# A change to a kernel

A Trainium2 kernel in raw Bass. Each change is traced through the code before it is run; then its result is given, and at the end why.

## The inputs

From the reference program:

~~~python
D_MODEL = 1024
BATCH = 1
SEQ = 512
DEPTH = 2
DEC_BATCH = 8
DEC_SEQ = 8
PAST_LEN = 512
PAGE_SIZE = 128
N_HEADS = 16
HEAD_DIM = D_MODEL // N_HEADS
N_A_LAYERS = DEPTH // 2
N_B_LAYERS = DEPTH - N_A_LAYERS
CONV_A_WIDTH = 31
FFN_CONV_WIDTH = 3
D_FF = ((8 * D_MODEL // 3 + 255) // 256) * 256
Q_BLOCK = 128
EPS = 1e-6
SB_BIAS_INIT = -7.0
kernel_name = 'yoco_conformer_stickbreak_decoder_step'
_drawn_inputs = setup_inputs
def setup_inputs(seed: int = 0) -> dict:
    key = jax.random.key(seed)
    ks = iter(jax.random.split(key, 40))
    def nrm(shape, scale):
        return jax.random.normal(next(ks), shape, jnp.float32) * scale
    def gain(shape):
        return 1.0 + nrm(shape, 0.05)
    n_pages = PAST_LEN // PAGE_SIZE
    n_used = DEC_BATCH * n_pages
    n_phys = n_used + n_used // 4
    page_table = jax.random.permutation(next(ks), n_phys)[:n_used].reshape(DEC_BATCH, n_pages).astype(jnp.int32)
    hd = N_HEADS * HEAD_DIM
    return {
        'x_prompt': nrm((BATCH, SEQ, D_MODEL), 1.0),
        'x_sample': nrm((DEC_BATCH, DEC_SEQ, D_MODEL), 1.0),
        'c_prompt': nrm((BATCH, D_MODEL), 1.0),
        'c_sample': nrm((DEC_BATCH, D_MODEL), 1.0),
        'state_conv_a': nrm((N_A_LAYERS, DEC_BATCH, CONV_A_WIDTH - 1, D_MODEL), 0.5),
        'state_ffn_conv': nrm((DEPTH, DEC_BATCH, FFN_CONV_WIDTH - 1, D_FF), 1.0),
        'cache_k': nrm((n_phys, PAGE_SIZE, N_HEADS, HEAD_DIM), 1.0),
        'cache_v': nrm((n_phys, PAGE_SIZE, N_HEADS, HEAD_DIM), 1.0),
        'page_table': page_table,
        'w_ada': nrm((DEPTH, D_MODEL, 6 * D_MODEL), D_MODEL ** -0.5),
        'b_ada': nrm((DEPTH, 6 * D_MODEL), 0.02),
        'g_pre_mix': gain((DEPTH, D_MODEL)),
        'g_post_mix': gain((DEPTH, D_MODEL)),
        'g_pre_ffn': gain((DEPTH, D_MODEL)),
        'g_post_ffn': gain((DEPTH, D_MODEL)),
        'w_a_in': nrm((N_A_LAYERS, D_MODEL, 2 * D_MODEL), D_MODEL ** -0.5),
        'w_a_dw': nrm((N_A_LAYERS, CONV_A_WIDTH, D_MODEL), CONV_A_WIDTH ** -0.5),
        'b_a_dw': nrm((N_A_LAYERS, D_MODEL), 0.02),
        'ln_a_g': gain((N_A_LAYERS, D_MODEL)),
        'ln_a_b': nrm((N_A_LAYERS, D_MODEL), 0.02),
        'w_a_out': nrm((N_A_LAYERS, D_MODEL, D_MODEL), D_MODEL ** -0.5),
        'g_kv': gain((D_MODEL,)),
        'w_kv': nrm((D_MODEL, 2 * hd), D_MODEL ** -0.5),
        'w_q': nrm((N_B_LAYERS, D_MODEL, hd), 0.5 * D_MODEL ** -0.5),
        'w_o': nrm((N_B_LAYERS, hd, D_MODEL), hd ** -0.5),
        'b_sb': SB_BIAS_INIT + nrm((N_B_LAYERS, N_HEADS), 0.1),
        'w_ffn_up': nrm((DEPTH, D_MODEL, 2 * D_FF), D_MODEL ** -0.5),
        'w_ffn_dw': nrm((DEPTH, FFN_CONV_WIDTH, D_FF), FFN_CONV_WIDTH ** -0.5),
        'b_ffn_dw': nrm((DEPTH, D_FF), 0.02),
        'w_ffn_down': nrm((DEPTH, D_FF, D_MODEL), D_FF ** -0.5),
    }
def setup_inputs(seed=0):
    import zlib
    import numpy as np
    out = dict(_drawn_inputs(seed))
    spreads = {}
    factors = {'ln_a_b': 3.499, 'b_ffn_dw': 5.696}
    for name, (base, spread) in spreads.items():
        noise = np.random.default_rng([zlib.crc32(name.encode()), seed]).standard_normal(out[name].shape)
        drawn = base * np.exp(spread * noise) if base else spread * noise
        out[name] = __import__('jax').numpy.asarray(drawn.astype(out[name].dtype))
    for name, factor in factors.items():
        out[name] = (out[name] * factor).astype(out[name].dtype)
    return out
~~~

## The kernel

This version passes the check below. Parts that the changes do not touch are left out, as marked.

~~~python
from collections import namedtuple
from contextlib import ExitStack
import numpy as np
import concourse.bass as bass
from concourse import mybir
F32 = mybir.dt.float32
F32R = mybir.dt.float32r
BF16 = mybir.dt.bfloat16
I32 = mybir.dt.int32
ALU = mybir.AluOpType
ACT = mybir.ActivationFunctionType
P = 128
D = 1024
C = D // P
TP = 512
NS, TS = 8, 8
# ... lines 17 to 19 left out
NB = 1 + NS
# ... lines 21 to 26 left out
WA = 31
WF = 3
PAGE = 128
PAGES = 4
# ... lines 31 to 44 left out
ADA_TILES = 4
GROUP = ADA_TILES * 4
GROUPS = DEPTH * MODS // GROUP
# ... lines 48 to 51 left out
HN = 3
# ... lines 53 to 116 left out
    at = {}
# ... lines 118 to 144 left out
    bank, free, drained = [], [], []
# ... lines 146 to 215 left out
        for out, at in ((made, k), (rounded, k - 1), (low, k - 2)):
# ... lines 217 to 233 left out
def trunk_kernel(nc, x_in, c_in, par_in, b_sb_in, w_ada, w_k8, w_down, state_a, state_f,
                 cache_kt, cache_v, page_table, y_out, conv_a_p, conv_a_s, ffn_tails, k_out, v_out):
    with ExitStack() as ctx:
# ... lines 237 to 265 left out
        bsb_row = place("bsb_row", [P, 1])
# ... lines 267 to 287 left out
        at = wide()
# ... lines 289 to 299 left out
        at[0] = first_at[0]
# ... lines 301 to 318 left out
        at = temp()
# ... lines 320 to 347 left out
        at = [att_from, temp()[1]]
# ... lines 349 to 351 left out
        z_seq = place("z_seq", [P, TP], at=at)
# ... lines 353 to 365 left out
        at = behind_raw(0)
        ident_f = place("ident_f", [P, P], at=at)
        att_st = place("att_st", [P, PAIRS, 2, TS], at=at)
        sp_st = place("sp_st", [P, PAIRS, 2, TS], at=at)
        o_seq = place("o_seq", [P, 2 * P], at=behind_raw(1))
# ... lines 371 to 375 left out
        ps = ctx.enter_context(nc.psum_tensor("ps", [P, 8, 512], F32))
# ... lines 377 to 380 left out
        STAT, MEAN_BANK, TAP_BANK = 2, (0, 3), 1
# ... lines 382 to 387 left out
        def by_seq(ap):
            return ap.unsqueeze(3).to_broadcast([P, C, NS, TS])
# ... lines 390 to 427 left out
        bias_row, v_doubled = sem("bias_row_summed"), sem("v_new_doubled")
        buffers_free, new_step = sem("attention_buffers_free"), sem("new_step")
        k_in, v_in = ([sem(f"{n}_page_in{s}") for s in range(PAGES)] for n in "kv")
        k_used, q_staged, new_staged = (sem(n) for n in ("k_pages_used", "q_seq_staged", "att_new_staged"))
# ... lines 432 to 435 left out
        seq_z_copied, seq_turned, seq_exped, seq_capped, seq_lned, seq_sp = (
# ... lines 437 to 439 left out
        seq_bank_free, pair_bank_free, seq_hi_done, pair_hi_done = (
            sem(n) for n in ("seq_bank_free", "pair_bank_free", "seq_o_hi", "pair_o_hi"))
        block = ctx.enter_context(nc.Block())
        def page_load(eng, i, t, buffer, cache, arrived):
            page = eng.value_load(pages[0:1, bass.ds(PAGES * i + t, 1)], min_val=0, max_val=N_PHYS - 1)
# ... lines 445 to 461 left out
        def _(sp):
            for j in range(X_LOADS):
                pair = slice(C // X_LOADS * j, C // X_LOADS * (j + 1))
                sp.dma_start(x[:, pair, :], x_in[:, pair, :]).then_inc(s_x[j], 16)
            def ada_piece(n):
                if n < PIECES:
                    sp.dma_start(ada_first[n][:], w_ada[n]).then_inc(ada_first_in[n], 16)
                    return
                if n in OWN_TILE or n in OWN_AGAIN:
                    again = n in OWN_AGAIN
                    j = n - (OWN_AGAIN if again else OWN_TILE).start
                    if again:
                        sp.wait_ge(ada_done, OWN_TILE.start + AGAIN_AT[j][1])
                    else:
                        sp.wait_ge(gemm_done, 2 * C)
                    sp.dma_start((ada_again if again else ada_own)[j][:], w_ada[n]).then_inc(ada_first_in[ADA_RING + j], 16)
                    return
                r = RING_AT[n]
                sp.wait_ge(ada_done, (RING_PIECES[r - ADA_RING] if r >= ADA_RING else r) + 1)
                sp.dma_start(ada_w[r % ADA_RING][:], w_ada[n]).then_inc(ada_in[r % ADA_RING], 16)
            def weights(n):
                bl = BLOCKS[LOAD_FIRST[n]]
                src = w_down if bl.phase == "down" else w_k8
                if n >= RING:
                    sp.wait_ge(s_lo, n - RING + 1)
                sp.dma_start(raw[n % RING][:, 0:bl.k * P], src[bl.row]).then_inc(w_in[n % RING], 16)
# ... lines 488 to 493 left out
            sp.dma_start(u_s[:], state_a).then_inc(s_state, 16)
# ... lines 495 to 508 left out
            sp.wait_ge(s_pages, 16)
            sp.wait_ge(s_lo, O_LOAD + 1)
            sp.wait_ge(buffers_free, 1)
            for t in range(PAGES):
                page_load(sp, 0, t, k_page, cache_kt, k_in)
            for i in range(1, NS):
                sp.wait_ge(k_used, i)
                for t in range(PAGES):
                    page_load(sp, i, t, k_page, cache_kt, k_in)
            sp.wait_ge(k_used, NS)
            for n in range(O_LOAD + 2, LOADS):
                weights(n)
            for c in (N_CHAINS - 2, N_CHAINS - 1):
                lo, hi = half_cols(CHAINS[c].half)
                for p in range(C // 2):
                    if c < N_CHAINS - 1:
                        sp.wait_ge(x_ready, c * (C // 2) + p + 1)
                    elif p < SUM_PAIRS:
                        sp.wait_ge(out_copied, p + 1)
                    else:
                        sp.wait_ge(x_ready, c * (C // 2) + p - SUM_PAIRS + 1)
                    sp.dma_start(y_out[:, 2 * p:2 * p + 2, lo:hi], x[:, 2 * p:2 * p + 2, lo:hi]).then_inc(x_stored, 16)
            sp.wait_ge(x_stored, 16 * C)
        @block.tensor
        def _(pe):
# ... lines 534 to 552 left out
            def one_half(b, ready=None, kbs=None):
# ... lines 554 to 557 left out
                if 0 in kbs:
                    pe.wait_ge(s_lo, LOAD[b] + 1)
                    if bl.part == 0:
                        bank_wait(b)
                for kb in kbs:
                    if ready is not None:
                        ready(kb)
                    at = bl.part * FH + kb
# ... lines 566 to 573 left out
            def stat_matmuls(src, start, stop):
                for b in range(2):
                    mm = pe.matmul(ps[:, 2 * STAT + b, 0:HALF], lhsT=mean_w[:], rhs=src[:, b * HALF:(b + 1) * HALF],
# ... lines 577 to 595 left out
            def ada_piece(n):
# ... lines 597 to 611 left out
                for j in range(2):
                    t = 2 * h + j
                    mm = pe.matmul(ps[32 * t:32 * t + 32, 7 if last else 6, :], lhsT=c_act[:, kb, :], rhs=w[:, j * 512:(j + 1) * 512],
                                   start=(kb == 0), stop=(kb == C - 1), skip_group_check=True)
                mm.then_inc(ada_done, 1)
            def turn_group(g):
                pe.wait_ge(mod_copied, g + 1)
                pe.wait_ge(mod_ready, g)
                for q in range(4):
                    mm = pe.matmul(ps[:, 6 if g >= GROUPS - 2 else 7, q * ADA_TILES * NB:(q + 1) * ADA_TILES * NB],
                                   lhsT=mod_t[:, q * P:(q + 1) * P],
                                   rhs=four_diag[:].rearrange("p a b -> p (a b)"), start=(q == 0), stop=True,
                                   skip_group_check=True)
# ... lines 625 to 633 left out
            def first_pieces(q):
                if q >= 2:
                    pe.wait_ge(*quarter(first_copied, mod_copied, q - 2))
                for kb in range(C):
# ... lines 638 to 640 left out
                    for t in range(4):
                        mm = pe.matmul(ps[32 * t:32 * t + 32, 6 + q % 2, 0:P], lhsT=c_act[:, kb, :],
                                       rhs=ada_first[n][:, (4 * k + t) * P:(4 * k + t + 1) * P],
                                       start=(kb == 0), stop=(kb == C - 1), skip_group_check=True)
# ... lines 645 to 717 left out
            def next_block(b):
# ... lines 719 to 724 left out
                elif bl.phase == "down" and bl.pos == 0:
                    ready = lambda kb: pe.wait_ge(act_ready, (2 * bl.layer + bl.half) * FC + bl.part * FH + kb + 1)
# ... lines 727 to 800 left out
            def z_pair(i):
                if i > 0:
                    pe.wait_ge(att_done, 2 * i)
                for c in range(4):
                    at, n = chunk_cols(c)
                    for j in range(2):
                        r, b0 = slice(HD * j, HD * j + HD), 3 * j * 512
                        pe.matmul(flat[:, b0 + at:b0 + at + n], lhsT=k_t[r, i, c * P:(c + 1) * P],
                                  rhs=q_t[r, i, c * P:TP],
                                  start=(c != 3), stop=True, skip_group_check=True)
                for j in range(2):
                    b0 = 3 * j * 512
                    for c in range(4):
                        at, n = chunk_cols(c)
                        mm = pe.matmul(flat[:, b0 + at:b0 + at + P], lhsT=ident[:], rhs=mask[:],
                                       start=False, stop=True, skip_group_check=True)
                    mm.then_inc(z_done, 1)
            def suffix_part(j, i, low):
                b0, part = 3 * j * 512, (sp_lo if low else sp_hi)[j]
                pe.wait_ge(sp_lo_done if low else sp_hi_done, 2 * i + (j + 1))
                for c in range(4):
                    at, n = chunk_cols(c)
                    pe.matmul(flat[:, b0 + at:b0 + at + n], lhsT=tri_r[:], rhs=part[:, at:at + n],
                              start=False, stop=True, skip_group_check=True)
                for c in range(3):
                    at = chunk_cols(c)[0]
                    for c2 in range(c + 1, 4):
                        at2, n2 = chunk_cols(c2)
                        mm = pe.matmul(flat[:, b0 + at + (c2 - c) * P:b0 + at + (c2 - c) * P + n2],
                                       lhsT=neg_ones_r[:], rhs=part[:, at2:at2 + n2],
                                       start=False, stop=True, skip_group_check=True)
                if low:
                    mm.then_inc(suffixed, 1)
            def av_pair(i):
# ... lines 835 to 837 left out
                for c in range(4):
                    at, n = chunk_cols(c)
                    for j in range(2):
                        mm = pe.matmul(ps[HD * j:HD * j + HD, 6, c * P:TP],
                                       lhsT=v_n[:, c, i * P + HD * j:i * P + HD * j + HD],
                                       rhs=w_att[j][:, at:at + n], start=(c == 0), stop=(c == 3), skip_group_check=True)
                mm.then_inc(av_done, 1)
            def seq_scores(i):
                pe.wait_ge(q_staged, 4 * i + 4)
                if i > 0:
                    pe.wait_ge(seq_bank_free, i)
                for t in range(PAGES):
                    pe.wait_ge(k_in[t], 16 * i + 16)
                    for a in range(2):
                        for j in range(4):
                            p = 2 * j + a
                            mm = pe.matmul(ps[32 * j:32 * j + 32, 7, t * PAGE:(t + 1) * PAGE], lhsT=q_seq[:, p, :],
                                           rhs=k_page[t][:, p * PAGE:(p + 1) * PAGE], start=(t == 0 and a == 0),
                                           stop=(a == 1), skip_group_check=True)
                mm.then_inc(k_used, 1)
            def turn_scores(i):
# ... lines 859 to 865 stand in the diff
                pe.matmul(ps[:, 7, :], lhsT=tri_r[:].bitcast(F32), rhs=att_s[:], start=False, stop=True, skip_group_check=True)
                pe.wait_ge(seq_later, PAGES * (i + 1))
                mm = pe.matmul(ps[:, 7, :], lhsT=neg_ones_r[:].bitcast(F32), rhs=z_seq[:], start=False, stop=True,
                               skip_group_check=True)
                mm.then_inc(seq_suffixed, 1)
            def seq_output(i):
# ... lines 872 to 875 left out
                for c in range(PAGES + 1):
                    if c < PAGES:
                        pe.wait_ge(v_in[c], 16 * i + 16)
                    for j in range(4):
                        w = (att_s[:, c * P:(c + 1) * P] if c < PAGES else staged)[:, 32 * j:32 * j + 32]
                        v = (v_page[c] if c < PAGES else v_n[:, 4])[:, 256 * j:256 * j + 256]
                        mm = pe.matmul(ps[32 * j:32 * j + 32, 7, 0:256], lhsT=w, rhs=v, start=(c == 0),
                                       stop=(c == PAGES), skip_group_check=True)
# ... lines 884 to 893 stand in the diff
                    pe.wait_ge(bank_free[BANK[b]], DRAINED[b])
                for p in range(PAIRS):
                    for j in range(2):
                        r = slice(HD * j, HD * j + HD)
                        mm = pe.matmul(ps[r, 7, p * 64:(p + 1) * 64], lhsT=k_t[r, p, TP:TT], rhs=q_t[r, p, TP:TT],
                                       start=(p == 0), stop=True, skip_group_check=True)
                mm.then_inc(new_step, 1)
                pe.wait_ge(new_step, 1)
                for j in range(2):
                    r = slice(HD * j, HD * j + HD)
                    pe.matmul(ps[r, 7, :], lhsT=one_row[0:1, 0:64],
                              rhs=bsb[0:1, j:HEADS:2].unsqueeze(2).to_broadcast([1, PAIRS, 64]),
                              start=False, stop=True, skip_group_check=True)
                for j in range(2):
                    r = slice(HD * j, HD * j + HD)
                    mm = pe.matmul(ps[r, 7, :], lhsT=ident[0:64, 0:64],
                                   rhs=mask_new[0:64, :].unsqueeze(1).to_broadcast([64, PAIRS, 64]),
                                   start=False, stop=True, skip_group_check=True)
                mm.then_inc(new_step, 1)
            def new_suffix():
                pe.wait_ge(new_step, 6)
                for j in range(2):
                    r = slice(HD * j, HD * j + HD)
                    mm = pe.matmul(ps[r, 7, :], lhsT=tri_r[r, r].bitcast(F32), rhs=sp_new[r].rearrange("p a q -> p (a q)"),
                                   start=False, stop=True, skip_group_check=True)
                mm.then_inc(new_step, 1)
            pe.wait_ge(s_const, CONSTS)
            for n in range(C):
# ... lines 922 to 929 left out
                elif n in (4, 5):
                    suffix_part(n - 4, 0, False)
                    suffix_part(n - 4, 0, True)
            new_scores()
            z_pair(1)
            new_suffix()
            av_pair(0)
            pe.wait_ge(new_step, 8)
            seq_scores(0)
            turn_scores(0)
            suffix_part(0, 1, False)
            suffix_part(0, 1, True)
            suffix_part(1, 1, False)
            seq_suffix(0)
            suffix_part(1, 1, True)
            seq_output(0)
            z_pair(2)
            turn_output(0)
            seq_scores(1)
            turn_scores(1)
            av_pair(1)
            for i in range(2, PAIRS):
                seq_suffix(i - 1)
                if i > 2:
                    av_pair(i - 1)
                seq_output(i - 1)
                suffix_part(0, i, False)
# ... lines 957 to 964 stand in the diff
            pe.wait_ge(pair_bank_free, PAIRS - 1)
            pe.wait_ge(att_done, 2 * PAIRS - 1)
            one_half(O0, kbs=range(C - 1))
            seq_suffix(PAIRS - 1)
# ... lines 969 to 973 left out
            for b in range(O0 + 1, len(BLOCKS)):
                if b == O0 + C:
                    pe.wait_ge(seq_bank_free, NS)
# ... lines 977 to 991 left out
        def _(act):
# ... lines 993 to 1014 left out
            def h_step(norm, n, h):
                o = STEP[norm, n, h]
                act.wait_ge(hn_made, o + 1)
                if norm == 0:
                    act.activation(h_hi[:, n, 0:TP], h_first[:, n // (C // 2), :], ACT.Identity, bias=mod[:, 0, n, 0:1])\
# ... lines 1020 to 1029 left out
                else:
                    layer, at = SHIFT[norm]
                    act.activation(h_hi[:, n, lo:hi], hn[o % HN][:, 0:hi - lo], ACT.Identity,
                                   bias=mod[:, layer, at + n, 0:1]).then_inc(h_hi_ready, 1)
            def silu_step(n, h):
                o = STEP[1, n, h]
                act.wait_ge(hn_made, o + 1)
                act.activation(hn[o % HN][:], hn[o % HN][:], ACT.Silu, bias=prm("ln_a_b", n), scale=prm("ln_a_g", n))\
# ... lines 1038 to 1062 left out
            act.activation(two(rs[:]), slot(STAT), ACT.Ln, bias=eps_col[:, 0:1]).then_inc(a_ln, 1)
# ... lines 1064 to 1077 left out
            def seq_products(i, taps_of):
# ... lines 1079 to 1082 left out
                for k in taps_of:
                    out, src, w = s_prod[:, :, :, k], u_s[:, i, :, k:k + TS], prm("w_a_dw", i * WA + k)
                    if k == 0:
                        ins = act.activation(out, src, ACT.Identity, bias=prm("b_a_dw", i), scale=w)
# ... lines 1087 to 1139 left out
            def ln_scale(h):
# ... lines 1141 to 1144 left out
                act.activation(rs[:, lo:hi], ps[:, 2 * STAT + h, 0:HALF], ACT.Ln, bias=eps_col[:, 0:1]).then_inc(a_ln, 1)
# ... lines 1146 to 1164 left out
            def stat_scale(c, what):
# ... lines 1166 to 1170 left out
                act.activation(rs[:, lo:hi], ps[:, 2 * STAT + h, 0:HALF], ACT.Ln, bias=eps_col[:, 0:1]).then_inc(ln_done, 1)
# ... lines 1172 to 1214 left out
            def drain_gate(b):
# ... lines 1216 to 1223 left out
                else:
                    act.activation(g_pad[g % 2][:, 2:2 + HP], bank[:, 0:HP], ACT.Copy)
                    act.activation(g_seq[g % 2][:, :, 2:2 + TS], seq(bank[:, HP:HALF]), ACT.Copy)
                if g > 0:
                    act.wait_ge(gelu_done, g)
                act.activation(cv[:], bank, ACT.Identity, bias=prm("b_ffn_dw", f), scale=prm("w_ffn_dw", f * WF + 2))\
# ... lines 1230 to 1248 left out
            def after_block(b):
                bl = BLOCKS[b]
                if bl.phase in ("a_out", "o") or (bl.phase == "down" and bl.part == 1):
# ... lines 1252 to 1284 left out
            def first_exp(j, i):
                act.wait_ge(z_done, 2 * i + (j + 1))
                act.activation(att[j][:], z_cols(j), ACT.Exp, bias=bsb[:, 2 * i + j:2 * i + j + 1]).then_inc(exped, 1)
            def ln(j, i):
                act.wait_ge(capped, 2 * i + (j + 1))
                act.activation(att[j][:], att[j][:], ACT.Ln, bias=1.0).then_inc(lned, 1)
# ... lines 1291 to 1294 left out
                act.activation(sp_hi[j][:], att[j][:], ACT.Copy).then_inc(sp_hi_done, 1)
            def weights(j, i):
                act.wait_ge(suffixed, 2 * i + (j + 1))
                act.activation(w_att[j][:], z_cols(j), ACT.Exp, bias=bsb[:, 2 * i + j:2 * i + j + 1]).then_inc(att_done, 1)
# ... lines 1299 to 1307 stand in the diff
            def seq_ln(i):
                act.wait_ge(seq_capped, i + 1)
                act.activation(att_s[:], att_s[:], ACT.Ln, bias=1.0).then_inc(seq_lned, 1)
            act.wait_ge(s_const, CONSTS)
# ... lines 1312 to 1329 left out
            act.wait_ge(new_step, 4)
            act.activation(new_sp, new_sp, ACT.Ln, bias=1.0).then_inc(new_step, 1)
            first_exp(0, 1)
# ... lines 1333 to 1342 stand in the diff
            seq_ln(0)
# ... lines 1344 to 1350 stand in the diff
                first_exp(0, i)
                first_exp(1, i)
                ln(0, i)
                seq_weights(i - 1)
                ln(1, i)
# ... lines 1356 to 1362 stand in the diff
            act.wait_ge(k_used, NS)
            split(KEY_SLOT_LOAD)
            seq_weights(PAIRS - 1)
            act.wait_ge(seq_av, NS)
            split(LATE_LOAD)
            for b in range(O0, len(BLOCKS)):
                after_block(b)
            lo, hi = half_cols(1)
# ... lines 1371 to 1376 left out
        def _(dve):
# ... lines 1378 to 1388 left out
            def scale_coef(j, l, at, gain):
                dve.scalar_tensor_tensor(out=a_mod[j][:], in0=mod[:, l, at:at + C, :], scalar=1.0, in1=gain_of(gain, l),
                                         op0=ALU.add, op1=ALU.mult).then_inc(coef_ready, 1)
# ... lines 1392 to 1394 left out
            def bias_mod(g):
# ... lines 1396 to 1399 left out
                src = ps[:, 6 if g >= GROUPS - 2 else 7, 0:GROUP * NB].rearrange("p (q t b) -> p t q b", q=4, b=NB)
                dve.wait_ge(mod_turned, g + 1)
                dve.tensor_tensor(out, src, b, ALU.add).then_inc(mod_ready, 1)
            COEF = {0: (0, 1), 2: (1, 3), 4: (0, 5), 5: (1, 7)}
            def norm_make(norm, n, h):
# ... lines 1405 to 1408 left out
                if n is None:
                    layer, at = SHIFT[norm]
                    t = hn_s[:].rearrange("p c (s t) -> p c s t", s=NS)
# ... lines 1412 to 1417 left out
                    dve.tensor_tensor(t, t, by_seq(mod[:, layer, at:at + C, 1:NB]), ALU.add).then_inc(hn_made, 1)
# ... lines 1419 to 1430 left out
            def norm_low(norm, n, h):
# ... lines 1432 to 1438 left out
                out, high, src = h_lo[:, n, lo:hi], h_hi[:, n, lo:hi].bitcast(F32), hn[o % HN][:, 0:hi - lo]
                if norm in (1, 3):
                    dve.tensor_tensor(out, src, high, ALU.subtract).then_inc(h_ready, 1)
                else:
                    layer, at = SHIFT[norm]
                    dve.scalar_tensor_tensor(out=out, in0=src, scalar=mod[:, layer, at + n, 0:1], in1=high,
                                             op0=ALU.add, op1=ALU.subtract).then_inc(h_ready, 1)
            for n in range(1, C):
# ... lines 1447 to 1449 left out
                dve.tensor_tensor(x_first[:], x_first[:], sq[:, n % 2, :], ALU.add).then_inc(first_acc, 1)
# ... lines 1451 to 1453 left out
            def first_mod(q):
                b = pair_of(par[:, PAR["b_ada"]:PAR["b_ada"] + C], q), pair_of(par[:, PAR["b_ada"] + C:PAR["b_ada"] + 2 * C], q)
                src = ps[:, 2 * STAT + q % 2, 0:ADA_TILES * NB].rearrange("p (t b) -> p t b", b=NB)
                shift, scale = (pair_of(mod[:, 0, j * C:(j + 1) * C], q) for j in range(2))
                dve.wait_ge(*quarter(first_turned, mod_turned, q))
                dve.tensor_tensor(shift, src[:, 0:2], b[0].unsqueeze(2).to_broadcast([P, 2, NB]), ALU.add)
                dve.tensor_tensor(scale, src[:, 2:4], b[1].unsqueeze(2).to_broadcast([P, 2, NB]), ALU.add)\
                    .then_inc(quarter(first_ready, mod_ready, q)[0], 1)
                dve.wait_ge(*quarter(first_ready, mod_ready, q))
                dve.scalar_tensor_tensor(out=pair_of(a_mod[0], q), in0=scale, scalar=1.0,
                                         in1=pair_of(gain_of("g_pre_mix", 0), q), op0=ALU.add, op1=ALU.mult)\
# ... lines 1465 to 1472 left out
            def first_low(n):
                dve.wait_ge(h_hi_ready, STEP[0, n, None] + 1)
                dve.scalar_tensor_tensor(out=h_lo[:, n, 0:TP], in0=h_first[:, n // (C // 2), :], scalar=mod[:, 0, n, 0:1],
                                         in1=h_hi[:, n, 0:TP].bitcast(F32), op0=ALU.add, op1=ALU.subtract)\
# ... lines 1477 to 1489 left out
            def tap(i, n):
# ... lines 1491 to 1493 left out
                if n >= DVE_TAPS[i]:
                    dve.wait_ge(taps, g + n)
                    if i < C - 1:
                        dve.tensor_tensor(tap_sum[:], ps[:, 5, :], tap_sum[:], ALU.add).then_inc(taps, 1)
                    elif n == DVE_TAPS[i]:
                        dve.wait_ge(pool_tap, POOL_DONE[i + 1])
                        dve.tensor_tensor(y[:, i, 0:TP], ps[:, 4, :], y[:, i, 0:TP], ALU.add).then_inc(taps, 1)
                    else:
                        dve.tensor_tensor(y[:, i, 0:TP], ps[:, 5, :], y[:, i, 0:TP], ALU.add).then_inc(taps, 1)
# ... lines 1503 to 1596 left out
            def drain_y(b):
                bl = BLOCKS[b]
                m, n = y_number(bl)[1], bl.pos
                if n:
# ... lines 1601 to 1603 left out
                    dve.tensor_tensor(y_sum[bl.half][:], y_sum[bl.half][:], y_sq[n % 2][:], ALU.add).then_inc(y_acc, 1)
# ... lines 1605 to 1621 left out
            def add_pair(c, p):
# ... lines 1623 to 1627 left out
                if p < C // 2:
                    spare = CHAINS[c].tight and p == 2
                    dve.tensor_tensor(x_sum[:], x_sum[:], (x_sq_spare if spare else x_sq)[:], ALU.add).then_inc(x_acc, 1)
                else:
                    dve.tensor_tensor(x_sum[:, 0, :], x_sum[:, 0, :], x_sum[:, 1, :], ALU.add).then_inc(x_acc, 1)
            def chain_steps(b):
                for c, ch in enumerate(CHAINS):
# ... lines 1635 to 1640 left out
                    for p in range(1, C // 2 + 1):
                        if at == ch.add[p - 1]:
# ... lines 1643 to 1656 left out
            def gate_conv(b):
# ... lines 1658 to 1663 left out
                for j in (1, 0):
                    w, signal = prm("w_ffn_dw", f * WF + j), cv_tap if j else conv_done
                    parts = [(cv[:, 0:np_], pad[:, j:j + np_])]
                    if bl.half:
                        parts.append((seq(cv[:, HP:HALF]), sq_pad[:, :, j:j + TS]))
                    if j == 0:
                        dve.wait_ge(cv_tap, g + 1)
                    for out, src in parts:
                        ins = dve.scalar_tensor_tensor(out=out, in0=src, scalar=w, in1=out, op0=ALU.mult, op1=ALU.add)
# ... lines 1673 to 1688 left out
            def after_block(b):
                bl = BLOCKS[b]
                if bl.phase in ("a_out", "o") or (bl.phase == "down" and bl.part == 1):
# ... lines 1692 to 1729 left out
            def softplus(j, i):
                dve.wait_ge(lned, 2 * i + (j + 1))
                dve.scalar_tensor_tensor(out=att[j][:], in0=z_cols(j), scalar=bsb[:, 2 * i + j:2 * i + j + 1],
                                         in1=att[j][:], op0=ALU.add, op1=ALU.max).then_inc(sp_done, 1)
# ... lines 1734 to 1736 left out
            def seq_o_copy(i):
                dve.wait_ge(seq_av, i + 1)
                dve.tensor_copy(o_seq[:], ps[:, 7, 0:2 * P]).then_inc(seq_o_copied, 1)
            def seq_o(i):
                dve.wait_ge(seq_o_turned, i + 1)
                for lo in range(2):
                    if lo:
# ... lines 1744 to 1750 stand in the diff
                            ins = dve.tensor_tensor(low, src, hi.bitcast(F32), ALU.subtract)
                        else:
                            ins = dve.tensor_copy(hi, src)
                    ins.then_inc(seq_bank_free if lo else seq_hi_done, 1)
            def pair_o(i):
                dve.wait_ge(av_done, i + 1)
                dve.tensor_copy(h_hi[:, i, 0:TP], ps[:, 6, :]).then_inc(pair_hi_done, 1)
# ... lines 1758 to 1763 stand in the diff
            def seq_max(i):
                dve.wait_ge(new_staged, 4 * i + 2)
                dve.tensor_copy(z_seq[:, (PAGES - 1) * P:], sp_st[:].rearrange("p a j q -> p (a j q)")).then_inc(seq_later, 1)
                dve.wait_ge(seq_lned, i + 1)
                dve.tensor_tensor(att_s[:], ps[:, 7, :], att_s[:], ALU.max).then_inc(seq_sp, 1)
                dve.wait_ge(seq_sp, i + 1)
                for c in range(PAGES - 1, 0, -1):
                    dve.wait_ge(seq_later, PAGES * (i + 1) - c)
                    dve.tensor_tensor(z_seq[:, (c - 1) * P:c * P], z_seq[:, c * P:(c + 1) * P], att_s[:, c * P:(c + 1) * P], ALU.add)\
# ... lines 1773 to 1778 stand in the diff
                    if n == 1:
                        cap(h, 0)
                    elif n == 2:
                        softplus(h, 0)
# ... lines 1783 to 1786 left out
            dve.tensor_scalar(new_sp, new_sp, EXP_CAP, None, ALU.min).then_inc(new_step, 1)
            dve.wait_ge(new_step, 5)
            dve.tensor_tensor(new_sp, ps[:, 7, :], new_sp, ALU.max).then_inc(new_step, 1)
            cap(0, 1)
# ... lines 1791 to 1796 stand in the diff
            seq_cap(0)
# ... lines 1798 to 1803 stand in the diff
                cap(0, i)
                cap(1, i)
                softplus(0, i)
                softplus(1, i)
                seq_o_copy(i - 1)
                softplus_lo(0, i)
# ... lines 1810 to 1815 stand in the diff
            split(KEY_SLOT_LOAD)
            pair_o(PAIRS - 1)
            seq_o_copy(PAIRS - 1)
            seq_o(PAIRS - 1)
            split(LATE_LOAD)
            for b in range(O0, len(BLOCKS)):
                after_block(b)
        @block.gpsimd
        def _(pool):
# ... lines 1825 to 1846 left out
            m3 = mask_new[:].rearrange("p (s q) -> p s q", s=NS)
            for n, (base, cm, pattern) in enumerate(((-1, -1, [[TS, NS], [1, TS]]), (0, 1, [[-TS, NS], [0, TS]]),
                                                     (TS - 1, -1, [[TS, NS], [0, TS]]))):
# ... lines 1850 to 1857 left out
            for q in range(QUARTERS):
                t = pair_of(hn_s, q).rearrange("p c (s t) -> p c s t", s=NS)
                scale, shift = (pair_of(m, q)[:, :, 1:NB].unsqueeze(3).to_broadcast([P, 2, NS, TS])
# ... lines 1861 to 1865 left out
                pool.tensor_tensor(t, t, shift, ALU.add).then_inc(first_seq_made, 1)
# ... lines 1867 to 1880 left out
            for i in range(C):
                out = y[:, i, 0:TP]
                for n in range(1, POOL_TAPS[i]):
# ... lines 1884 to 1891 left out
                    pool.tensor_tensor(out, tap_prod[(g - 1) % PRODS][:] if n == 1 else out, tap_prod[g % PRODS][:], ALU.add)\
                        .then_inc(pool_tap, 1)
                    if i and n == LATE_SUM:
                        pool.wait_ge(taps, TAP_DONE[i - 1])
                        pool.tensor_tensor(y[:, i - 1, 0:TP], y[:, i - 1, 0:TP], tap_sum[:], ALU.add).then_inc(conv_summed, 1)
# ... lines 1897 to 1903 left out
            pool.affine_select(out=bsb_sel[:], in_=bsb_sel[:], compare_op=ALU.is_ge, fill=0.0, base=0,
                               pattern=[[-TS, HEADS]], channel_multiplier=1).then_inc(s_const, 1)
            pool.wait_ge(s_const, 20)
            pool.affine_select(out=bsb_sel[:], in_=bsb_sel[:], compare_op=ALU.is_ge, fill=0.0, base=TS - 1,
                               pattern=[[TS, HEADS]], channel_multiplier=-1).then_inc(s_const, 1)
# ... lines 1909 to 1918 left out
            def second_half(layer):
# ... lines 1920 to 1926 left out
                def save_tail(i):
# ... lines 1928 to 1931 left out
                    pool.tensor_copy(tails[:, i, 2:].rearrange("p (s t) -> p s t", t=2), g_seq[j][:, :, TS:TS + 2])\
# ... lines 1933 to 1959 left out
            pool.tensor_copy(ident_f[:], ident[:]).then_inc(buffers_free, 1)
# ... lines 1961 to 1966 left out
            def stage_q(i):
                for j in range(2):
                    r = slice(HD * j, HD * j + HD)
                    for a in range(2):
                        at = 2 * TS * a + TS * j
                        pool.tensor_copy(q_seq[r, a:PAIRS:2, at:at + TS], q_t[r, a:PAIRS:2, TP + i * TS:TP + (i + 1) * TS])\
                            .then_inc(q_staged, 1)
            def stage_new(dst, src, i):
                for j in range(2):
                    r = slice(HD * j, HD * j + HD)
                    pool.tensor_copy(dst[r, :, j, :], src[r, :, i * TS:(i + 1) * TS]).then_inc(new_staged, 1)
# ... lines 1978 to 1981 left out
            for t in range(PAGES):
                page_load(pool, 0, t, v_page, cache_v, v_in)
            pool.wait_ge(new_step, 6)
            stage_new(sp_st, sp_new, 0)
            pool.wait_ge(new_step, 8)
            stage_new(att_st, att_new, 0)
            for i in range(1, NS):
                pool.wait_ge(k_used, i)
                stage_q(i)
                pool.wait_ge(seq_suffixed, i)
                stage_new(sp_st, sp_new, i)
                pool.wait_ge(seq_av, i)
                for t in range(PAGES):
                    page_load(pool, i, t, v_page, cache_v, v_in)
                stage_new(att_st, att_new, i)
            pool.wait_ge(av_done, PAIRS)
            pool.wait_ge(seq_o_turned, NS)
# ... lines 1999 to 2005 left out
_OUTS = [("y_t", (P, C, TT)), ("conv_a_p", (P, C, WA - 1)), ("conv_a_s", (P, C, NS, WA - 1 + TS)),
# ... lines 2007 to 2012 left out
def kernel(**inputs):
# ... lines 2014 to 2016 left out
    tokens = np.concatenate([v["x_prompt"].reshape(TP, D), v["x_sample"].reshape(NS * TS, D)])
# ... lines 2018 to 2042 left out
    arrays = {
# ... lines 2044 to 2050 left out
        "state_a": np.pad(_features(v["state_conv_a"][0]).transpose(0, 3, 1, 2), ((0, 0), (0, 0), (0, 0), (0, TS))),
        "state_f": _features(v["state_ffn_conv"]).transpose(1, 0, 4, 2, 3).reshape(DEPTH, P, FC, NS * (WF - 1)),
        "cache_kt": v["cache_k"].reshape(N_PHYS, PAGE, PAIRS, P).transpose(0, 3, 2, 1).reshape(N_PHYS, P, PAIRS * PAGE),
        "cache_v": v["cache_v"].reshape(N_PHYS, PAGE, D),
        "page_table": v["page_table"].reshape(1, NS * PAGES).astype(np.int32),
# ... lines 2056 to 2069 left out
    ca_s = ca_s[:, :, :, TS:].transpose(2, 3, 1, 0).reshape(1, NS, WA - 1, D)
    tails = tails.reshape(DEPTH, P, FC, NB, 2).transpose(0, 3, 4, 2, 1).reshape(DEPTH, NB, 2, FF)
    return (y[:TP].reshape(1, TP, D), y[TP:].reshape(NS, TS, D), ca_p, ca_s, tails[:, :1], tails[:, 1:],
            k[:TP].reshape(1, TP, HEADS, HD), val[:TP].reshape(1, TP, HEADS, HD),
            k[TP:].reshape(NS, TS, HEADS, HD), val[TP:].reshape(NS, TS, HEADS, HD))
~~~

## The check

Each version is built for the chip and then run in the instruction-level simulator with its race detector on. The run must end, and the outputs must be finite and agree with the reference within bounds. A version can fail by a data race, a semaphore race, a deadlock, NaN or inf, wrong values, a read of memory that it has not written, or a refusal by the build. The simulator fills memory that was never written with NaN and refuses most reads of bytes that still belong to an earlier tile. The race detector takes semaphore waits and drains, with what follows from them, as order. Queue order serves between TensorE's matmuls and transposes, except in the row-tile case below; on another engine it does not order a compute instruction's write after an earlier compute instruction's read, whatever the distance. It also counts as data races, when nothing orders them, two engines on one PSUM bank and 32-partition quadrant, reads included; two matmuls from different row tiles of one tiling mode into one bank and quadrant; and two Pool instructions in which different Q7 cores both read or both write the same 16 partitions, the cores being counted from each operand's start partition. A wait on an engine's compute instruction covers its earlier compute instructions. Most reads of SBUF or PSUM bytes last written under another tensor's name are refused, padding included.

## Change 1, to the kernel above

~~~diff
--- before.py
+++ after.py
@@ -859,7 +859,7 @@
                 pe.wait_ge(seq_z_copied, i + 1)
                 for c in range(4):
                     mm = pe.matmul(ps[:, 7, c * P:(c + 1) * P], lhsT=z_seq[:, c * P:(c + 1) * P], rhs=ident_f[:],
-                                   start=(c == 0), stop=True, skip_group_check=True)
+                                   start=(c == 0), stop=True, is_transpose=True, skip_group_check=True)
                 mm.then_inc(seq_turned, 1)
             def seq_suffix(i):
                 pe.wait_ge(seq_sp, i + 1)
@@ -884,10 +884,10 @@
                 mm.then_inc(seq_av, 1)
             def turn_output(i):
                 pe.wait_ge(seq_o_copied, i + 1)
-                columns = ident_f[:].rearrange("p (j a b) -> p j a b", a=2, b=2 * TS)
                 for a in range(2):
-                    mm = pe.matmul(ps[:, 7, 256 + 64 * a:320 + 64 * a], lhsT=o_seq[:, a * P:(a + 1) * P],
-                                   rhs=columns[:, :, a], start=(a == 0), stop=True, skip_group_check=True)
+                    at = 256 + a * (P - 2 * TS)
+                    mm = pe.matmul(ps[:, 7, at:at + P], lhsT=o_seq[:, a * P:(a + 1) * P],
+                                   rhs=ident_f[:], start=(a == 0), stop=True, is_transpose=True, skip_group_check=True)
                 mm.then_inc(seq_o_turned, 1)
             def new_scores():
                 for b in (Q1 + C - 2, Q1 + C - 1):
@@ -957,8 +957,8 @@
                 turn_output(i - 1)
                 suffix_part(0, i, True)
                 suffix_part(1, i, False)
+                suffix_part(1, i, True)
                 seq_scores(i)
-                suffix_part(1, i, True)
                 turn_scores(i)
                 if i + 1 < PAIRS:
                     z_pair(i + 1)
@@ -1299,9 +1299,6 @@
             def seq_weights(i):
                 act.wait_ge(seq_suffixed, i + 1)
                 act.activation(att_s[:], ps[:, 7, :], ACT.Exp).then_inc(seq_att, 1)
-            def seq_copy(i):
-                act.wait_ge(k_used, i + 1)
-                act.activation(z_seq[:], ps[:, 7, :], ACT.Identity, bias=bsb_row[:]).then_inc(seq_z_copied, 1)
             def seq_exp(i):
                 act.wait_ge(seq_turned, i + 1)
                 act.activation(att_s[:], ps[:, 7, :], ACT.Exp).then_inc(seq_exped, 1)
@@ -1333,10 +1330,8 @@
             act.wait_ge(new_step, 7)
             act.activation(att_new[:].rearrange("p a q -> p (a q)"), ps[:, 7, :], ACT.Exp).then_inc(new_step, 1)
             first_exp(1, 1)
-            act.wait_ge(bias_row, 1)
             ln(0, 1)
             ln(1, 1)
-            seq_copy(0)
             softplus_hi(0, 1)
             softplus_hi(1, 1)
             seq_exp(0)
@@ -1344,7 +1339,6 @@
             weights(0, 1)
             seq_weights(0)
             weights(1, 1)
-            seq_copy(1)
             seq_exp(1)
             seq_ln(1)
             for i in range(2, PAIRS):
@@ -1356,7 +1350,6 @@
                 softplus_hi(0, i)
                 softplus_hi(1, i)
                 weights(0, i)
-                seq_copy(i)
                 weights(1, i)
                 seq_exp(i)
                 seq_ln(i)
@@ -1744,7 +1737,7 @@
                         dve.wait_ge(seq_hi_done, i + 1)
                     for j in range(2):
                         r = slice(HD * j, HD * j + HD)
-                        src = ps[r, 7, 256:384].rearrange("p (a t h q) -> p t a h q", a=2, h=2, q=TS)[:, :, :, j]
+                        src = ps[r, 7, 256:512].rearrange("p (a t g h q) -> p t a g h q", a=2, g=2, h=2, q=TS)[:, :, :, 0, j]
                         hi, low = (h[r, :, TP + i * TS:TP + (i + 1) * TS].rearrange("p (t a) q -> p t a q", a=2)
                                    for h in (h_hi, h_lo))
                         if lo:
@@ -1758,6 +1751,9 @@
                 dve.wait_ge(pair_hi_done, i + 1)
                 dve.tensor_tensor(h_lo[:, i, 0:TP], ps[:, 6, :], h_hi[:, i, 0:TP].bitcast(F32), ALU.subtract)\
                     .then_inc(pair_bank_free, 1)
+            def seq_copy(i):
+                dve.wait_ge(k_used, i + 1)
+                dve.tensor_scalar(z_seq[:], ps[:, 7, :], bsb_row[:], None, ALU.add).then_inc(seq_z_copied, 1)
             def seq_cap(i):
                 dve.wait_ge(seq_exped, i + 1)
                 dve.tensor_scalar(att_s[:], att_s[:], EXP_CAP, None, ALU.min).then_inc(seq_capped, 1)
@@ -1773,6 +1769,7 @@
                         .then_inc(seq_later, 1)
             dve.wait_ge(s_const, CONSTS)
             dve.tensor_reduce(out=bsb_row[:], in_=bsb_sel[:], axis=mybir.AxisListType.X, op=ALU.add).then_inc(bias_row, 1)
+            dve.wait_ge(bias_row, 1)
             for n in range(C):
                 after_block(Q1 + n)
                 for h in range(2):
@@ -1791,6 +1788,7 @@
             cap(1, 1)
             softplus(0, 1)
             softplus(1, 1)
+            seq_copy(0)
             softplus_lo(0, 1)
             softplus_lo(1, 1)
             pair_o(0)
@@ -1798,6 +1796,7 @@
             seq_max(0)
             seq_o_copy(0)
             seq_o(0)
+            seq_copy(1)
             seq_cap(1)
             seq_max(1)
             for i in range(2, PAIRS):
@@ -1810,6 +1809,7 @@
                 softplus_lo(1, i)
                 seq_o(i - 1)
                 pair_o(i - 1)
+                seq_copy(i)
                 seq_cap(i)
                 seq_max(i)
             dve.wait_ge(k_used, NS)
~~~

### Trace

1. Hunks in order.
 - `turn_scores`: `is_transpose=True` on four fp32 matmuls, `z_seq` x `ident_f`, into bank 7.
 - `turn_output`: two 64-column products become two 128-column transposes at columns 256 and 368 of bank 7.
 - PE loop: `suffix_part(1, i, True)` now precedes `seq_scores(i)`.
 - ACT: `seq_copy` definition, its calls for 0, 1 and i, and `act.wait_ge(bias_row, 1)` go away. Each call carried `k_used >= i+1`.
 - DVE `seq_o`: reads `ps[r, 7, 256:512]` split a, t, g, h, q with g = 0.
 - DVE: gains `seq_copy` (bank 7 + `bsb_row` into `z_seq`, increments `seq_z_copied`), a `bias_row` wait, and calls for 0, 1 and i.

2. Are the `turn_scores` operands legal, and does accumulation survive? `z_seq` and `ident_f` are placed without a dtype, and both already multiplied fp32 partners; `ps` is F32, so the output matches the input type. c=0 has start, which clears the bits of bank 7 on all four quadrants; c=1..3 write columns 128, 256 and 384 with clear bits, so they overwrite. `seq_suffix` then adds the `tri_r` and `neg_ones_r` products with `start=False`, which needs the bits set. The Trainium skill's PSUM page says 1- and 2-byte transposes never accumulate, and that bf16 and fp8 ones left the bit clear on their own outputs, but that an fp32 transpose did set it. The output is fp32, so the suffix sums accumulate. The value is `z_seq.T` either way.

3. `turn_output` columns. Formerly column 256+64a+16t+8h+q took row m = 32t+16a+8h+q of `o_seq`. Now a=0 places row m at 256+m, covering 256..383. For a=1, `at = 256 + 112 = 368`, covering 368..495. The read takes 256+128a+32t+8h+q. With a=0 that is m = 32t+8h+q, correct. With a=1, column 384+32t+8h+q is m = 16+32t+8h+q, also correct.

4. Does the overlap 368..383 damage anything? It receives a=0 rows 112..127, then a=1 rows 0..15, with the bit set, so it may be a sum. In the read's layout these columns are a=0, t=3, g=1, and the read fixes g=0; the last a=0 column read is 256+96+15 = 367. They are never read. Columns 496..511 are not rewritten; they are a=1, t=3, g=1, also unread. Both transposes use the same full-array row tile, so queue order serves between them.

5. Are all 128 rows of `o_seq` finite? `seq_output` writes 32 partitions for each j=0..3 at columns 0:256, and `seq_o_copy` copies all of them. The new transposes read no unwritten byte. After indexing, the source is p, t, a, q = 64, 4, 2, 8 against `hi` "p t a q" of the same sizes, with partition slice r at 0 or 64.

6. `bsb_row`: `tensor_reduce` writes it and increments `bias_row`; `dve.wait_ge(bias_row, 1)` stands right behind, which is what a same-engine scalar read needs. `tensor_scalar` with a [P,1] fp32 scalar, one PSUM input and an SBUF output is legal. ACT's only printed use of `bsb_row` went with `seq_copy`.

7. `seq_copy(i)` against bank 7. It waits `k_used >= i+1`, set by the last score matmul; matmuls complete in order. PE rewrites the bank in `turn_scores` only after `seq_z_copied >= i+1`. For i=0, ACT's `att_new` read is before `new_step` 8, which PE waits for before `seq_scores(0)`. For i=3, `seq_scores(3)` waits `seq_bank_free >= 3`, the increment of `seq_o(2)`'s low pass. No two engines meet there.

8. `z_seq` reuse: DVE queue order does not order a write after its own earlier read. For i=1, `seq_max(0)` read `z_seq` in adds counted by `seq_later`; PE waits `seq_later >= 4` in `seq_suffix(0)`, and its later `seq_scores(1)` raises `k_used` to 2, which DVE awaits. PE's own read in `seq_suffix(0)` is earlier in that stream too. At i=7 the figures are `seq_later` 28 and `k_used` 8, the same chain. `seq_max(i)` overwrites columns 384.. before its `seq_lned` wait, but `seq_cap(i)` already waited `seq_exped`, which follows `seq_turned` and hence PE's read and the copy.

9. First write of `z_seq` over older tenants of its space: the placement lines are partly left out. `k_used` 1 follows PE's `new_step` 8 wait (ACT's earlier work, and DVE's up to `new_step` 6) and `q_staged` 4 (Pool's earlier work). Between step 6 and the copy, DVE issues only `cap` and `softplus` on `att`. Every engine's older use visible here is ordered.

10. What did ACT lose with the `k_used` waits? `seq_exp(i)` writes `att_s`, last read by `seq_output(i-1)`. It waits `seq_turned >= i+1`, later on PE than that read. DVE's `seq_max(i-1)` reads of `att_s` precede `seq_later`, hence the same PE point. `weights(1, i)` writes `w_att[1]` after `suffixed >= 2i+2`; `av_pair(i-1)` is ahead of that on PE, for i=2 through the `av_pair(1)` before the loop. `first_exp(0, i)` needs `z_done`, behind `att_done >= 2i`, behind `sp_lo_done >= 2i`, so DVE's reads of `att` are finished.

11. Deadlock in the prologue? PE: `seq_scores(0)`, then `turn_scores(0)` on `seq_z_copied` 1. DVE reaches `seq_copy(0)` after `softplus(1, 1)`, which needs `lned` 4; ACT gives it from `z_done` 4 and `capped` 4, all available from `z_pair(1)`. `softplus_lo` follows the copy, and PE asks for `sp_lo_done` only after `turn_scores(0)`. For i=1, DVE's `seq_o(0)` frees the bank, PE scores, DVE's `seq_copy(1)` runs, then ACT's `seq_exp(1)`. No cycle.

12. Middle trip, i=3. PE: `seq_suffix(2)`, `av_pair(2)`, `seq_output(2)`, `suffix_part(0,3,False)`, `turn_output(2)`, low 0, high 1, low 1, `seq_scores(3)`. Low 1 needs `sp_lo_done` 8, from `softplus_lo(1,3)`, behind `seq_o_copy(2)` (fed by `seq_output(2)`) and ACT's `softplus_hi(1,3)`. None needs `seq_scores(3)`. DVE next runs `seq_o(2)` (`seq_o_turned` 3, issued), `pair_o(2)` (`av_done` 3, issued), then `seq_copy(3)` on `k_used` 4. The scores already needed `seq_bank_free` 3, later on DVE than `softplus_lo(1,3)`, so moving the suffix earlier adds no new dependence. At i=7, PE skips `z_pair(8)`; the tail waits `att_done >= 15`, given by `weights(0, 7)`.

13. Semaphore counts: `seq_z_copied` still rises once per i from one engine, 8 in all; `k_used` is only waited on. No increment has a second source.

14. Weighing. No printed line yields a race, a cycle or a wrong column. The riskiest new access is the fp32 transpose that later matmuls accumulate onto, closed by the fp32 bit behaviour in step 2; next is the overlap at 368..383, closed by the g=0 index. How the builder treats a `start=False` transpose over written columns is a small unknown. The forecast is that the version should pass.

Verdict before the run: it passes the check (chance of passing: 86 in 100).

### Result

The version passed the check. It also gave the right result on a Trainium2 chip.

## Why change 1 passed

A near version failed with a data race:

~~~text
PsumBankConflict: PSUM bank conflict (core 0): DVE READ(ps) and the earlier PE WRITE(ps) both use PSUM bank 7, partitions 0-31, and nothing orders them: the earlier instruction is PE instruction #5828 and engine DVE is only synchronized with PE instructions through #5815.
Prior Instruction I-8002 :  PE Matmult out=[dt.float32@ps_set+3968:[[4096, 32], [1, 128]]] in=[dt.float32@k_page3_194_set+128:[[1024, 128], [1, 128]], dt.float32@q_seq_192_set+32:[[256, 128], [1, 32]]] start_tensor_calc=False stop_tensor_calc=True tile_size=(128, 32) tile_position=(0, 0) 
[cut]
~~~

From that version to this one (the hunks that bear on the fault; 8 others are left out):

~~~diff
--- before.py
+++ after.py
@@ -843,10 +843,9 @@
                                        rhs=w_att[j][:, at:at + n], start=(c == 0), stop=(c == 3), skip_group_check=True)
                 mm.then_inc(av_done, 1)
-            def seq_scores(i, part):
-                if part == 0:
-                    pe.wait_ge(q_staged, 4 * i + 4)
-                    if i > 0:
-                        pe.wait_ge(seq_bank_free, i)
-                for t in (2 * part, 2 * part + 1):
+            def seq_scores(i):
+                pe.wait_ge(q_staged, 4 * i + 4)
+                if i > 0:
+                    pe.wait_ge(seq_bank_free, i)
+                for t in range(PAGES):
                     pe.wait_ge(k_in[t], 16 * i + 16)
                     for a in range(2):
@@ -1761,8 +1753,6 @@
                     .then_inc(pair_bank_free, 1)
             def seq_copy(i):
-                for part in range(2):
-                    half = slice(2 * part * P, 2 * (part + 1) * P)
-                    dve.wait_ge(k_used, 2 * i + part + 1)
-                    dve.tensor_scalar(z_seq[:, half], ps[:, 7, half], bsb_row[:], None, ALU.add).then_inc(seq_z_copied, 1)
+                dve.wait_ge(k_used, i + 1)
+                dve.tensor_scalar(z_seq[:], ps[:, 7, :], bsb_row[:], None, ALU.add).then_inc(seq_z_copied, 1)
             def seq_cap(i):
                 dve.wait_ge(seq_exped, i + 1)
~~~

The easiest place to break is bank 7 between PE's score matmuls and DVE's new `seq_copy`. Here `seq_scores` runs `for t in range(PAGES)` and only its last matmul carries `mm.then_inc(k_used, 1)`. DVE does `dve.wait_ge(k_used, i + 1)` before reading `ps[:, 7, :]`, and `turn_scores` writes the bank only after `seq_z_copied`.

The near version signalled `k_used` after each two pages and let DVE read the first 256 columns while PE wrote the last 256. The message's write at 3968 = 7 x 512 + 384, from `k_page3` at 128 and `q_seq` at 32, is page t = 3, p = 1 (a = 1, j = 0), in the second part. DVE was synchronized only through #5815, likely the last matmul of part 0 of i = 0: thirteen matmuls on comes exactly that write, #5828. The message cuts off the DVE instruction, so the first-half `tensor_scalar` is likely the reader.

Disjoint columns do not help: message and PSUM page both go by bank and 32-partition quadrant, and the page reports a hardware error for it.

The other risk, adding matmuls onto an fp32 transpose, rests on the PSUM page's measurement that such a transpose sets `has_written`. The chip run gave right values.

The trace in hindsight. The forecast was right. Step 7 decided it: `k_used >= i+1` comes from the last score matmul, and `turn_scores` waits for `seq_z_copied >= i+1`, so the copy never shares bank 7 with a write. Step 2 closed the accumulation risk.

Step 13 says "`k_used` is only waited on"; in fact PE increments it once per `seq_scores`, 8 in all, from one engine, so its conclusion stands.

Steps 7 and 9 lean partly on left-out lines: the waits of `seq_output`, and the placement of `z_seq`. The result settles the doubt of step 14 about a `start=False` transpose over written columns: the build accepts it, and columns 368..383 are not read.

To carry over. When a PSUM read moves to another engine or is split into column parts, check that its wait covers the last matmul into that bank and quadrant, since disjoint columns of one bank still conflict.
